# A change to a kernel

A Trainium2 kernel in Tile. Each change is traced through the code before it is run; then its result is given, and at the end why.

## The inputs

From the reference program:

~~~python
D_MODEL = 1024
BATCH = 1
SEQ = 256
DEPTH = 2
D_MIX = D_MODEL
D_RG = D_MIX // 2
RG_BLOCKS = 8
RG_BLOCK_W = D_RG // RG_BLOCKS
CONV_W = 4
RG_C = 8.0
GLA_HEADS = 4
GLA_VD = D_MIX - D_RG
GLA_KD = GLA_VD // 2
GLA_DK = GLA_KD // GLA_HEADS
GLA_DV = GLA_VD // GLA_HEADS
GLA_RANK = 16
GLA_TAU = 16.0
GLA_CHUNK = 64
D_IN = 2 * D_RG + 2 * GLA_KD + 2 * GLA_VD + GLA_RANK
D_FF = 2816
N_EXPERTS = 8
TOP_K = 2
N_DENSE = (DEPTH + 1) // 2
N_MOE = DEPTH // 2
EPS = 1e-6
kernel_name = "hybrid_rglru_gla_moe_adaln_trunk"
_drawn_inputs = setup_inputs
def setup_inputs(seed: int = 0) -> dict:
    key = jax.random.key(seed)
    ks = jax.random.split(key, 32)
    def nrm(k, shape, scale):
        return scale * jax.random.normal(k, shape, jnp.float32)
    a0 = jax.random.uniform(ks[13], (DEPTH, D_RG), jnp.float32, 0.9, 0.999)
    a_root = a0 ** (1.0 / RG_C)
    rg_lambda = jnp.log(a_root) - jnp.log1p(-a_root)
    return {
        "x": nrm(ks[0], (BATCH, SEQ, D_MODEL), 1.0),
        "c": nrm(ks[1], (BATCH, D_MODEL), 1.0),
        "ada_w": nrm(ks[2], (DEPTH, D_MODEL, 6 * D_MODEL), 0.5 * D_MODEL ** -0.5),
        "ada_b": nrm(ks[3], (DEPTH, 6 * D_MODEL), 0.01),
        "norm_mix_g": 1.0 + nrm(ks[4], (DEPTH, D_MODEL), 0.05),
        "norm_ffn_g": 1.0 + nrm(ks[5], (DEPTH, D_MODEL), 0.05),
        "w_in": nrm(ks[6], (DEPTH, D_MODEL, D_IN), D_MODEL ** -0.5),
        "rg_conv_w": nrm(ks[7], (DEPTH, CONV_W, D_RG), CONV_W ** -0.5),
        "rg_conv_b": nrm(ks[8], (DEPTH, D_RG), 0.01),
        "rg_wa": nrm(ks[9], (DEPTH, RG_BLOCKS, RG_BLOCK_W, RG_BLOCK_W), RG_BLOCK_W ** -0.5),
        "rg_ba": nrm(ks[10], (DEPTH, D_RG), 0.01),
        "rg_wx": nrm(ks[11], (DEPTH, RG_BLOCKS, RG_BLOCK_W, RG_BLOCK_W), RG_BLOCK_W ** -0.5),
        "rg_bx": nrm(ks[12], (DEPTH, D_RG), 0.01),
        "rg_lambda": rg_lambda,
        "gla_wg2": nrm(ks[14], (DEPTH, GLA_RANK, GLA_KD), GLA_RANK ** -0.5),
        "gla_bg": nrm(ks[15], (DEPTH, GLA_KD), 0.1),
        "gla_norm_g": 1.0 + nrm(ks[16], (DEPTH, GLA_DV), 0.05),
        "w_out": nrm(ks[17], (DEPTH, D_MIX, D_MODEL), D_MIX ** -0.5),
        "ffn_w1": nrm(ks[18], (N_DENSE, D_MODEL, D_FF), D_MODEL ** -0.5),
        "ffn_w3": nrm(ks[19], (N_DENSE, D_MODEL, D_FF), D_MODEL ** -0.5),
        "ffn_w2": nrm(ks[20], (N_DENSE, D_FF, D_MODEL), D_FF ** -0.5),
        "router_w": nrm(ks[21], (N_MOE, D_MODEL, N_EXPERTS), D_MODEL ** -0.5),
        "moe_w1": nrm(ks[22], (N_MOE, N_EXPERTS, D_MODEL, D_FF), D_MODEL ** -0.5),
        "moe_w3": nrm(ks[23], (N_MOE, N_EXPERTS, D_MODEL, D_FF), D_MODEL ** -0.5),
        "moe_w2": nrm(ks[24], (N_MOE, N_EXPERTS, D_FF, D_MODEL), D_FF ** -0.5),
        "final_g": 1.0 + nrm(ks[25], (D_MODEL,), 0.05),
    }
def setup_inputs(seed=0):
    import zlib
    import numpy as np
    out = dict(_drawn_inputs(seed))
    spreads = {}
    factors = {'rg_conv_b': 4.403, 'rg_ba': 64.0, 'rg_bx': 44.518, 'gla_bg': 3.915, 'gla_norm_g': 3.926}
    for name, (base, spread) in spreads.items():
        noise = np.random.default_rng([zlib.crc32(name.encode()), seed]).standard_normal(out[name].shape)
        drawn = base * np.exp(spread * noise) if base else spread * noise
        out[name] = __import__('jax').numpy.asarray(drawn.astype(out[name].dtype))
    for name, factor in factors.items():
        out[name] = (out[name] * factor).astype(out[name].dtype)
    return out
~~~

## The kernel

This version passes the check below. Parts that the changes do not touch are left out, as marked.

~~~python
from contextlib import ExitStack
import concourse.bass as bass
import concourse.tile as tile
from concourse import mybir
from concourse._compat import with_exitstack
from concourse.masks import make_identity
F32 = mybir.dt.float32
F32R = mybir.dt.float32r
BF16 = mybir.dt.bfloat16
I32 = mybir.dt.int32
AF = mybir.ActivationFunctionType
ALU = mybir.AluOpType
AX = mybir.AxisListType
PSUM = bass.MemoryType.PSUM
P = 128
H = 64
SEQ, D, DEPTH = 256, 1024, 2
NT = SEQ // P
KD = D // P
DFF = 2816
KF = DFF // P
NE = 8
# ... lines 23 to 30 stand in the diff
X_AT = 0
# ... lines 32 to 40 stand in the diff
    off = 0
    for name, n in (
        ("nmg", 16), ("nfg", 16), ("cT", 8), ("convw", 32), ("convb", 8), ("ba", 8),
        ("bx", 8), ("lam", 8), ("bg", 4), ("glag", 2), ("rw", 64), ("ab", 96),
    ):
        _COLS[name] = (off, n)
        off += n
    return off
NCOLS = _plan_cols()
@with_exitstack
def trunk(
    ctx: ExitStack,
# ... lines 53 to 63 left out
    f1: bass.AP,
    f3: bass.AP,
    f2: bass.AP,
    m1: bass.AP,
    m3: bass.AP,
    m2: bass.AP,
    fg: bass.AP,
    out: bass.AP,
):
    nc = tc.nc
    pe, dve, act, pool = nc.tensor, nc.vector, nc.scalar, nc.gpsimd
# ... lines 75 to 82 stand in the diff
    banks = [front.enter_context(tc.tile_pool(name="psa", bufs=4, space=PSUM))]
    uid = [0]
    def nm(s):
        uid[0] += 1
        return f"{s}{uid[0]}"
    def pa():
        return banks[0].tile([P, 512], F32, tag="a", name=nm("pa"))
    def pb():
        return psb.tile([P, 512], F32, tag="b", name=nm("pb"))
    def pm():
        return psm.tile([P, 512], F32, tag="m", name=nm("pm"))
    def const(shape, dt, name, pl=cst):
        return pl.tile(shape, dt, tag=name, name=name)
    BANKS = (pm, pm, pa, pa)
    pools = [rawp]
    once = []
    last_load = []
    def slot():
        if once:
            pl = once.pop(0)
        else:
            pl = pools.pop(0)
            pools.append(pl)
        if callable(pl):
            return pl()
        return pl.tile([P, 2048], F32, tag="raw", name=nm("raw"))
    def load(ap):
        t = slot()
        last_load[:] = [nc.sync.dma_start(t[:], ap)]
        return t
    def split(src, n=1024):
        hi = splp.tile([P, 1024], F32R, tag="whi", name=nm("whi"))
        lo = splp.tile([P, 1024], F32R, tag="wlo", name=nm("wlo"))
        with ExitStack() as order:
            if holds:
                for i in holds.pop(0):
                    order.enter_context(tc.issue_after(i.ins))
            act.activation(hi[:, :n], src, AF.Copy)
            dve.tensor_tensor(lo[:, :n], src, hi[:, :n].bitcast(F32), op=ALU.subtract)
        return hi, lo
    holds = []
    def hold(*plan):
        holds[:] = [behind for n, *behind in plan for _ in range(n)]
    def mm3(ps, l_hi, l_lo, r_hi, r_lo, first, last):
        pe.matmul(ps, l_hi, r_hi, start=first, stop=False)
        pe.matmul(ps, l_hi, r_lo, start=False, stop=False)
        return pe.matmul(ps, l_lo, r_hi, start=False, stop=last)
    cv = const([P, NCOLS], F32, "cv")
    act.dma_start(cv[:], cols)
    xs = const([P, NT, D], F32, "xs")
# ... lines 133 to 143 left out
    cs = const([P, KD], F32, "cs")
    act.activation(cs[:], col("cT", 0, 8), AF.Silu)
    cact = const([P, KD, 32], F32, "cact", pre)
    dve.tensor_copy(cact[:], cs[:].unsqueeze(2).to_broadcast([P, KD, 32]))
# ... lines 148 to 175 left out
    pool.affine_select(cmf[:], cmf[:], pattern=[[1, P]], compare_op=ALU.is_ge, fill=0.0,
                       base=0, channel_multiplier=-1)
# ... lines 178 to 180 left out
    def transpose(o, i):
        return pe.transpose(o, i, ident[:i.shape[0], :i.shape[0]])
    gate_m = const([P, D], F32, "gate_m", pre)
    gate_f = const([P, D], F32, "gate_f")
# ... lines 185 to 188 left out
    def ada(layer, kind, on_dve=True, bank=pb):
        n = ("sh_m", "sc_m", "gt_m", "sh_f", "sc_f", "gt_f").index(kind)
        is_gate = kind[:2] == "gt"
        acc = pre.tile([P, D], F32, tag="acc", name=nm("acc"))
# ... lines 193 to 200 left out
        if not on_dve:
            ps = bank()
# ... lines 203 to 217 left out
        if is_gate:
# ... lines 219 to 221 left out
            dst = gate_m if kind == "gt_m" else gate_f
# ... lines 223 to 229 left out
        else:
            r = P
            if on_dve:
                r = 64
                ps = pm()
# ... lines 235 to 239 left out
            tp = pm()
            for b in range(4):
                transpose(tp[:, b * P:b * P + r], row[:r, b * P:(b + 1) * P])
            tv = tp[:].rearrange("p (b i h c) -> p c i h b", i=2, h=2, c=32)[:, 0]
# ... lines 244 to 256 left out
        queue.extend([g, 4] for g in slices)
    def left():
        return sum(n for _, n in queue)
# ... lines 260 to 262 left out
        for _ in range(n):
# ... lines 264 to 283 left out
    def norm(kind, layer, h_hi, h_lo, alone=False):
        turned = []
# ... lines 286 to 299 left out
        def modulate():
            a, b = mod["sc_" + kind, layer], mod["sh_" + kind, layer]
            marks = []
            for j in range(4):
                tv = turned[j][:].rearrange("p (k t) -> p k t", k=2)
                h = pre.tile([P, 2, SEQ], F32, tag="h32", name=nm("h32"), bufs=2)
                for kk in range(2):
                    k = 2 * j + kk
                    ai = act.activation(h[:, kk, :], tv[:, kk, :], AF.Identity, bias=b[:, k:k + 1],
                                        scale=a[:, k:k + 1])
                o = slice(2 * j, 2 * j + 2)
                dve.tensor_copy(h_hi[:, o, :], h[:])
                di = dve.tensor_tensor(h_lo[:, o, :], h[:], h_hi[:, o, :].bitcast(F32), op=ALU.subtract)
# ... lines 313 to 322 left out
    def stationary_pair(ps, unit, h_hi, h_lo):
        parts = [split(unit[:, 0:1024]), split(unit[:, 1024:2048])]
        pv = ps.rearrange("p (b t) -> p b t", b=2)
        for b in range(2):
            for k in range(KD):
                hi, lo = parts[k // 4]
# ... lines 329 to 334 left out
    def residual(units, l_hi, l_lo, gate, block, n_fill=0, keep=0):
        acc = [[pb(), pb()], [pa(), pa()]]
        n = 2 * len(units)
        def add(k0, parts, t, c):
            for i, (hi, lo) in enumerate(parts):
                k = k0 + i
                last = mm3(acc[t][c][:], l_hi[:, k, t * P:(t + 1) * P], l_lo[:, k, t * P:(t + 1) * P],
                           hi[:, c * 512:(c + 1) * 512], lo[:, c * 512:(c + 1) * 512], k == 0, k == n - 1)
            return last
# ... lines 344 to 353 left out
        parts = parts_of(len(units) - 2) + parts_of(len(units) - 1)
# ... lines 355 to 363 left out
    def mixer(layer, fills, h_hi, h_lo, after_norm, next_block):
        with (tc.tile_pool(name=f"mix{layer}", bufs=1) as mp,
              tc.tile_pool(name=f"mid{layer}", bufs=1, side="right", reuse_waits="tile") as md):
# ... lines 367 to 465 left out
            tp = pm()
            tv = tp[:].rearrange("p (t b c) -> p t b c", t=2, b=2)
# ... lines 468 to 486 left out
            def natural(u0, dst, func):
                ps = [pa(), pa()]
                for i in range(2):
                    w = load_fill(win[layer, u0 + i], fills[u0 + i])
                    for j in range(2):
                        hi, lo = split(w[:, j * 1024:(j + 1) * 1024])
# ... lines 493 to 501 left out
            vg = cst.tile([P, NT, D], F32, tag="xn", name=nm("vg"))
# ... lines 503 to 521 left out
            for i in range(2):
                ps = pa()
# ... lines 524 to 560 left out
            for b in range(2):
                tp = pm()
                tv = tp[:].rearrange("p (h t) -> p h t", h=2)
# ... lines 564 to 572 left out
    def dense(layer, per_unit, h_hi, h_lo, next_block):
        fill(AT_DENSE)
        with tc.tile_pool(name="ffn", bufs=1) as fp:
            a_hi = fp.tile([P, KF, SEQ], F32R, tag="a_hi", name="a_hi")
            a_lo = fp.tile([P, KF, SEQ], F32R, tag="a_lo", name="a_lo")
            for u in range(11):
                p1, p3 = pa(), pa()
# ... lines 580 to 588 left out
            last = residual([f2[i] for i in range(11)], a_hi, a_lo, gate_f, next_block(), n_fill=1, keep=LATE_ADA)
# ... lines 590 to 592 left out
    def router_set():
        layer = DEPTH - 1
        A, B = mod["sc_f", layer], mod["sh_f", layer]
# ... lines 596 to 605 left out
    def router_block():
        rwa, lb = ready["rwa"], ready["lb"]
        l = const([P, NT, NE], F32, "l")
        xT = cst.tile([P, KD, SEQ], F32, tag="xn", name="xT")
# ... lines 610 to 612 left out
        def block(t, c):
# ... lines 614 to 617 left out
            tp = pm()
            tv = tp[:].rearrange("p (k s) -> p k s", k=4)
# ... lines 620 to 634 left out
    def experts():
        A, B = mod["sc_f", DEPTH - 1], mod["sh_f", DEPTH - 1]
        l, rss = ready["l"], ready["rss"]
        front.close()
        banks[:] = [ctx.enter_context(tc.tile_pool(name=n, bufs=b, space=PSUM, reuse_waits="tile"))
                    for n, b in (("psi", 3), ("pso", 1))]
        ep = ctx.enter_context(tc.tile_pool(name="moe", bufs=1, reuse_waits="tile"))
        def et(shape, name, dt=F32, bufs=1):
            return ep.tile(shape, dt, tag=name, name=nm(name), bufs=bufs)
        more = ctx.enter_context(tc.tile_pool(name="more", bufs=MORE, side="right", reuse_waits="tile"))
        first = ctx.enter_context(ExitStack())
        ahead = first.enter_context(tc.tile_pool(name="ahead", bufs=AHEAD, side="right", reuse_waits="tile"))
        once.extend([ahead] * AHEAD + [more] * MORE + [rawp] * RAW_BUFS)
        once.append(lambda: cst.tile([P, 2048], F32, tag="xn", name=nm("raw")))
        once.append(lambda: et([P, 2048], "big"))
        pools[:] = [more] * MORE + [rawp] * RAW_BUFS
        t_hi, t_lo = et([P, NT, D], "t_hi", F32R), et([P, NT, D], "t_lo", F32R)
        tri8 = et([P, NE, NE], "tri8")
        pool.memset(tri8[:], 1.0)
        pool.affine_select(tri8[:], tri8[:], pattern=[[1, NE], [-1, NE]], compare_op=ALU.is_gt, fill=0.0,
                           base=0, channel_multiplier=0)
        gt_, eq_ = et([P, NT, NE, NE], "gt_"), et([P, NT, NE, NE], "eq_")
        le = l[:].unsqueeze(3).to_broadcast([P, NT, NE, NE])
        lj = l[:].unsqueeze(2).to_broadcast([P, NT, NE, NE])
        dve.tensor_tensor(eq_[:], lj, le, op=ALU.is_equal)
        dve.tensor_tensor(eq_[:], eq_[:], tri8[:].unsqueeze(1).to_broadcast([P, NT, NE, NE]), op=ALU.mult)
        dve.tensor_tensor(gt_[:], lj, le, op=ALU.is_gt)
        dve.tensor_tensor(gt_[:], gt_[:], eq_[:], op=ALU.add)
        rank = et([P, NT, NE], "rank")
        dve.tensor_reduce(rank[:], gt_[:], axis=AX.X, op=ALU.add)
        sel = et([P, NT, NE], "sel")
        dve.tensor_scalar(sel[:], rank[:], 2.0, None, op0=ALU.is_lt)
        selb = et([P, NT, NE], "selb", BF16)
        dve.tensor_copy(selb[:], sel[:])
        mx = et([P, NT], "mx")
        dve.tensor_reduce(mx[:], l[:], axis=AX.X, op=ALU.max)
        gates = et([P, NT, NE], "gates")
        dve.tensor_tensor(gates[:], l[:], mx[:].unsqueeze(2).to_broadcast([P, NT, NE]), op=ALU.subtract)
        expd = act.activation(gates[:], gates[:], AF.Exp)
        dve.tensor_tensor(gates[:], gates[:], sel[:], op=ALU.mult)
        den = et([P, NT], "den")
        dve.tensor_reduce(den[:], gates[:], axis=AX.X, op=ALU.add)
        dve.reciprocal(den[:], den[:])
        dve.tensor_tensor(gates[:], gates[:], den[:].unsqueeze(2).to_broadcast([P, NT, NE]), op=ALU.mult)
        tri, oneb = et([P, P], "tri", BF16), et([P, P], "oneb", BF16)
        pool.memset(tri[:], 1.0)
        pool.affine_select(tri[:], tri[:], pattern=[[1, P]], compare_op=ALU.is_gt, fill=0.0,
                           base=0, channel_multiplier=-1)
        pool.memset(oneb[:], 1.0)
        pp = pm()
# ... lines 685 to 688 left out
        pos = et([P, NT, NE], "pos")
        dve.scalar_tensor_tensor(pos[:], pv, 1.0, sel[:], op0=ALU.add, op1=ALU.mult)
        iota_i = et([P, 2, P], "h32", I32, bufs=2)[:, 0, :]
        pool.iota(iota_i, pattern=[[1, P]], base=1, channel_multiplier=0)
        iota = et([P, P], "iota")
        dve.tensor_copy(iota[:], iota_i)
        def turned(oh, dt):
            tp = pm()
            tv = tp[:, :SEQ].rearrange("p (t s) -> p t s", t=NT)
            for t in range(NT):
                transpose(tv[:, t, :], oh[:, t, :].bitcast(F32))
            o = et([P, NT, P], "oht", dt, bufs=4)
            act.activation(o[:], tv, AF.Copy)
            return o
        idx_i = et([P, NE], "idx_i", I32)
# ... lines 704 to 712 stand in the diff
            o = et([P, NE], name)
            m, eq = placed["m"], placed["eq"]
            dve.tensor_tensor(eq[:], m[:], src.unsqueeze(1).to_broadcast(sq), op=ALU.mult)
            dve.tensor_reduce(o[:], eq[:], axis=AX.X, op=ALU.add)
            return o
        def place():
            cnt_ps = pm()
            for t in range(NT):
                pe.matmul(cnt_ps[:, :NE], oneb[:], selb[:, t, :], start=(t == 0), stop=(t == NT - 1))
            cnt, key = et([P, NE], "cnt"), et([P, NE], "key")
            act.activation(cnt[:], cnt_ps[:, :NE], AF.Copy)
            pool.tensor_scalar(key[:], cnt[:], float(NE), None, op0=ALU.mult)
            pool.tensor_tensor(key[:], key[:], idx[:], op=ALU.subtract)
            pool.memset(key[:, 0:1], 2.0 * SEQ * NE)
            kj, ke = key[:].unsqueeze(1).to_broadcast(sq), key[:].unsqueeze(2).to_broadcast(sq)
            m, eq = (ep.tile(sq, F32, tag=n_, name=nm(n_)) for n_ in ("pm_", "pe_"))
            def summed(v):
                for n_ in (4, 2, 1):
                    pool.tensor_tensor(v[:, :, :n_], v[:, :, :n_], v[:, :, n_:2 * n_], op=ALU.add)
                return v[:, :, 0]
            pool.tensor_tensor(m[:], kj, ke, op=ALU.subtract)
            pool.tensor_scalar(m[:], m[:], 0.0, 1.0, op0=ALU.max, op1=ALU.min)
            rank = summed(m)
            pool.tensor_tensor(eq[:], rank.unsqueeze(1).to_broadcast(sq), idx[:].unsqueeze(2).to_broadcast(sq),
                               op=ALU.subtract)
            pool.tensor_tensor(eq[:], eq[:], eq[:], op=ALU.mult)
            pool.tensor_scalar(eq[:], eq[:], 1.0, -1.0, op0=ALU.min, op1=ALU.mult)
            pool.tensor_scalar(m[:], eq[:], 1.0, None, op0=ALU.add)
            pool.tensor_tensor(eq[:], m[:], idx[:].unsqueeze(1).to_broadcast(sq), op=ALU.mult)
            number_i = et([P, NE], "number_i", I32)
            pool.tensor_copy(number_i[:], summed(eq))
            placed.update(m=m, eq=eq, cnt=cnt, number=number_i)
        def place_rest():
            for name, src in (("pos", pos), ("gates", gates)):
                placed[name] = [by_place(src[:, t, :], f"{name}_p{t}") for t in range(NT)]
            over_f = by_place(placed["cnt"][:], "over_f")
            dve.tensor_tensor(over_f[:], over_f[:], cap[:], op=ALU.is_gt)
            over = et([P, NE + 1], "over", I32)
            dve.tensor_copy(over[:, :NE], over_f[:])
            most = et([P, 1], "most")
            dve.tensor_reduce(most[:], over_f[:], axis=AX.X, op=ALU.max)
            dve.tensor_copy(over[:, NE:], most[:])
            past = et([P, NT, NE], "past")
            for t in range(NT):
                dve.tensor_tensor(past[:, t, :], placed["pos"][t][:], cap[:], op=ALU.subtract)
            placed.update(past=past, over=over)
        def of_place(w_, p, u):
            if p and p not in ids:
                with tc.issue_after(last_load[0].ins):
                    ids[p] = nc.values_load(placed["number"][0:1, p:p + 1], engines=(mybir.EngineType.SP,),
                                            min_val=0, max_val=NE - 1)
# ... lines 764 to 792 stand in the diff
                    dve.tensor_scalar(r32[:], rss[t][:], 32.0, None, op0=ALU.mult)
                    with ExitStack() as order:
                        if t == NT - 1:
                            order.enter_context(tc.issue_after(ready["xT"].ins))
                            order.enter_context(tc.issue_after(ohi.ins))
                        act.activation(t_hi[:, t, :], xs[:, t, :], AF.Copy, scale=r32[:])
# ... lines 799 to 982 stand in the diff
                for i in range(2):
# ... lines 984 to 990 stand in the diff
        def steps(p):
            for c in range(6):
                a = inner(p, c)
                def rest_of(c=c, a=a):
# ... lines 995 to 1001 stand in the diff
                    if c == 5 and not wide_place(p) and (p - WIDE) % 2 and p + 1 < NE:
                        prepare(tuple(range(p + 1, min(p + 3, NE))))
                yield rest_of
            acc = None
# ... lines 1006 to 1011 stand in the diff
                            last_gain()
                yield rest_of
        def all_steps(places):
            for p in places:
                yield from steps(p)
        prepare((0,))
        streams = [all_steps(range(WIDE)), all_steps(range(WIDE, NE))]
        left_over = None
        for i in map(int, TURNS):
            rest_of = next(streams[i])
            if left_over:
                left_over()
            left_over = rest_of
        left_over()
        fgt = aa["fgt"]
        fin = et([P, NT, D], "big")
        def last_norm():
            for t in range(NT):
                for c in range(2):
                    square(t, c)
                rs = rms(t)
# ... lines 1033 to 1101 stand in the diff
        return norm(kind, layer, *hs[kind, layer], alone)
    hs = {}
    put(ada(0, "sh_m", *ON[7]), ada(0, "sc_m", *ON[7]))
    fill(X_AT)
    nc.sync.dma_start(xs[:], x.rearrange("(b p) d -> p b d", p=P))
    block, modulate = fresh("m", 0, True)
    for t in range(NT):
        for c in range(2):
            block(t, c)
    rest()
    modulate()
# ... lines 1113 to 1120 left out
def _layouts(np, a):
# ... lines 1122 to 1125 left out
    def k_units(w, cols):
        w = w.reshape(KD, P, -1, 256)
# ... lines 1128 to 1133 left out
    cols = np.concatenate([
# ... lines 1135 to 1137 left out
        a["router_w"][0].reshape(KD, P, NE).transpose(1, 0, 2).reshape(P, KD * NE),
# ... lines 1139 to 1151 left out
    return {
        "x": f(a["x"].reshape(SEQ, D)),
        "cols": f(cols),
        "ada_w": f(a["ada_w"].reshape(DEPTH, 4, 2, P, 6, D).transpose(0, 4, 1, 3, 2, 5).reshape(DEPTH, 6, 4, P, 2 * D)),
        "ada_b": f(a["ada_b"]),
        "win": np.stack([win_units(w) for w in a["w_in"]]),
        "winf": f(a["w_in"][:, :, 2560:].reshape(DEPTH, KD, P, 16).transpose(0, 2, 1, 3).reshape(DEPTH, P, P)),
# ... lines 1159 to 1165 left out
        "m1": np.stack([moe_units(w) for w in a["moe_w1"][0]]),
        "m3": np.stack([moe_units(w) for w in a["moe_w3"][0]]),
# ... lines 1168 to 1170 left out
def kernel(**inputs):
# ... lines 1172 to 1179 left out
    for name, a in laid.items():
        arrays[f"in_{name}_dram"] = a
        args.append(nc.dram_tensor(f"in_{name}_dram", a.shape, _mybir.dt.from_np(a.dtype), kind="ExternalInput").ap())
    args.append(nc.dram_tensor("out_0_dram", (SEQ, D), F32, kind="ExternalOutput").ap())
# ... lines 1184 to 1187 left out
~~~

## The check

Each version is built for the chip and then run in the instruction-level simulator with its race detector on. The run must end, and the outputs must be finite and agree with the reference within bounds. A version can fail by a data race, a semaphore race, a deadlock, NaN or inf, wrong values, a read of memory that it has not written, or a refusal by the build. The simulator fills memory that was never written with NaN and refuses most reads of bytes that still belong to an earlier tile. Tile gives a tile its slot at its first write; tiles of one tag take their slots in the order in which the code first writes them, while other ready work may be reordered; a deadlock over slots is found when the kernel is built. The race detector takes semaphore waits and drains, with what follows from them, as order. Queue order serves between TensorE's matmuls and transposes, except in the row-tile case below; on another engine it does not order a compute instruction's write after an earlier compute instruction's read, whatever the distance. It also counts as data races, when nothing orders them, two engines on one PSUM bank and 32-partition quadrant, reads included; two matmuls from different row tiles of one tiling mode into one bank and quadrant; and two Pool instructions in which different Q7 cores both read or both write the same 16 partitions, the cores being counted from each operand's start partition. A wait on an engine's compute instruction covers its earlier compute instructions. Most reads of SBUF or PSUM bytes last written under another tensor's name are refused, padding included.

## Change 1, to the kernel above

~~~diff
--- before.py
+++ after.py
@@ -23,8 +23,8 @@
 EPS = 1e-6
 TAU = 16.0
 RAW_BUFS = 6
-MORE = 4
-AHEAD = 3
+MORE = 7
+AHEAD = 2
 SPLIT_BUFS = 5
 HOLD_N = {0: (1, 0, 0, 0, 3), "f": (0,), 1: (2, 0, 0, 0, 2)}
 LATE_ADA = 0
@@ -32,9 +32,9 @@
 AT_DENSE = 4
 ON = ((False,), (False,), (True,), (True,), (True,), (True,), (False,), (False,), (False,), (True,))
 FILLS = ((2, 1, 1, 1, 1, 1, 1, 1, 1, 2), (0, 0, 1, 3, 0, 0, 0, 0, 0, 0))
-HOLD_E = (0, 2, 1, 1, 1)
+GROUPS = ((64, 32), (64, 64), (64, 32), (64,), (64,), (64,), (64,), (32,))
+SLOTS = tuple(sum(g) for g in GROUPS)
 WIDE = 3
-Q = 32
 TURNS = "00000" + "110" * 18 + "10" * 4 + "11111"
 _COLS = {}
 def _plan_cols():
@@ -75,8 +75,8 @@
     cst = ctx.enter_context(tc.tile_pool(name="cst", bufs=1))
     wk = ctx.enter_context(tc.tile_pool(name="wk", bufs=2))
     rawp = ctx.enter_context(tc.tile_pool(name="rawp", bufs=RAW_BUFS))
-    splp = ctx.enter_context(tc.tile_pool(name="splp", bufs=SPLIT_BUFS))
     front = ctx.enter_context(ExitStack())
+    splp = front.enter_context(tc.tile_pool(name="splp", bufs=SPLIT_BUFS))
     pre = front.enter_context(tc.tile_pool(name="pre", bufs=1))
     psb = ctx.enter_context(tc.tile_pool(name="psb", bufs=2, space=PSUM))
     psm = ctx.enter_context(tc.tile_pool(name="psm", bufs=2, space=PSUM))
@@ -704,9 +704,8 @@
         pool.iota(idx_i[:], pattern=[[1, NE]], base=0, channel_multiplier=0)
         idx, cap = et([P, NE], "idx"), et([P, NE], "cap")
         pool.tensor_copy(idx[:], idx_i[:])
-        pool.memset(cap[:, :WIDE], float(P))
-        pool.memset(cap[:, WIDE:NE - 1], float(H))
-        pool.memset(cap[:, NE - 1:], float(Q))
+        for p in range(NE):
+            pool.memset(cap[:, p:p + 1], float(SLOTS[p]))
         sq = [P, NE, NE]
         placed, ids = {}, {}
         def by_place(src, name):
@@ -764,29 +763,21 @@
             return w_[0, u] if p == 0 else w_[bass.ds(ids[p], 1), u].rearrange("o p n -> (o p) n")
         def wide_place(p):
             return p < WIDE
-        def slots(p):
-            return P if wide_place(p) else H if p < NE - 1 else Q
         def gate_of(p, t):
             return (gates[:, t, 0:1] if p == 0 else placed["gates"][t][:, p:p + 1])
+        def one_hot(dst, p, t, lo, n):
+            slot_of = pos[:, t, 0:1] if p == 0 else placed["pos"][t][:, p:p + 1]
+            return dve.tensor_scalar(dst, iota[:, lo:lo + n].unsqueeze(1).to_broadcast([P, dst.shape[1], n]), slot_of,
+                                     None, op0=ALU.is_equal)
         xe = {}
         def prepare(places):
-            oh = et([P, NT, 2, P], "oh", F32R)
-            at = {}
-            for i, p in enumerate(places):
-                n = slots(p)
-                lo_ = i * P + (0 if i else P - n)
-                at[p] = lo_, lo_ + n
+            n = sum(SLOTS[p] for p in places)
+            oh = et([P, NT, P], "oh", F32R)
+            at = 0
+            for p in places:
                 for t in range(NT):
-                    slot_of = pos[:, t, 0:1] if p == 0 else placed["pos"][t][:, p:p + 1]
-                    if wide_place(p):
-                        ohi = dve.tensor_scalar(oh[:, t, i, :], iota[:], slot_of, None, op0=ALU.is_equal)
-                    else:
-                        ohi = dve.tensor_scalar(oh[:, t, i, :].rearrange("p (i s) -> p i s", s=n),
-                                                iota[:, :n].unsqueeze(1).to_broadcast([P, P // n, n]), slot_of, None,
-                                                op0=ALU.is_equal)
-            base, end = at[places[0]][0], at[places[-1]][1]
-            n = end - base
-            marks = []
+                    ohi = one_hot(oh[:, t:t + 1, at:at + SLOTS[p]], p, t, 0, SLOTS[p])
+                at += SLOTS[p]
             if places[0] == 0:
                 for t in range(NT):
                     r32 = et([P, 1], f"r32_{t}")
@@ -799,184 +790,118 @@
                         dve.scalar_tensor_tensor(t_lo[:, t, :], xs[:, t, :], r32[:], t_hi[:, t, :].bitcast(F32),
                                                  op0=ALU.mult, op1=ALU.subtract)
                 place()
-            xs_of = {}
             for p in places:
-                if wide_place(p):
-                    xs_of[p] = et([P, KD, P], "x_hi", F32R), et([P, KD, P], "x_lo", F32R)
-                else:
-                    xs_of[p] = et([P, KD, slots(p)], "x_n", bufs=2), None
+                xe[p] = (et([P, KD, SLOTS[p]], "x_w") if wide_place(p) else et([P, KD, SLOTS[p]], "x_n", bufs=2))
             for k in range(0, KD, 2):
                 gp = pm()
                 gv = gp[:, :2 * n].rearrange("p (k s) -> p k s", k=2)
                 for kk in range(2):
                     for i, src in enumerate((t_hi, t_lo)):
                         for t in range(NT):
-                            pe.matmul(gv[:, kk, :], src[:, t, (k + kk) * P:(k + kk + 1) * P],
-                                      oh[:, t].rearrange("p i s -> p (i s)")[:, base:end],
+                            pe.matmul(gv[:, kk, :], src[:, t, (k + kk) * P:(k + kk + 1) * P], oh[:, t, :n],
                                       start=(i + t == 0), stop=(i + t == NT))
+                at = 0
                 for p in places:
-                    r = slice(at[p][0] - base, at[p][1] - base)
-                    x_hi, x_lo = xs_of[p]
-                    dst = et([P, 2, P], "h32", bufs=2)[:] if wide_place(p) else x_hi[:, k:k + 2, :]
                     for kk in range(2):
-                        ai = act.activation(dst[:, kk, :], gv[:, kk, r], AF.Identity,
-                                            bias=B[:, k + kk:k + kk + 1], scale=A[:, k + kk:k + kk + 1])
-                    if not wide_place(p):
-                        continue
-                    dve.tensor_copy(x_hi[:, k:k + 2, :], dst)
-                    di = dve.tensor_tensor(x_lo[:, k:k + 2, :], dst, x_hi[:, k:k + 2, :].bitcast(F32),
-                                           op=ALU.subtract)
-                    marks.append((ai, di))
-            if places[0] == 0:
-                hold((HOLD_E[0],), (HOLD_E[1], expd, ohi), *((n_, *m) for n_, m in zip(HOLD_E[2:], marks)))
-            for i, p in enumerate(places):
-                xe[p] = (*xs_of[p], turned(oh[:, :, i, :], F32R))
-        aa = {}
-        def turn(p, c, a):
+                        act.activation(xe[p][:, k + kk, :], gv[:, kk, at:at + SLOTS[p]], AF.Identity,
+                                       bias=B[:, k + kk:k + kk + 1], scale=A[:, k + kk:k + kk + 1])
+                    at += SLOTS[p]
+        aa, late = {}, []
+        def groups(p):
+            lo = 0
+            for m in GROUPS[p]:
+                yield lo, m, H // m
+                lo += m
+        def spread(p):
+            aa["oht", p] = []
+            for lo, m, _ in groups(p):
+                oh = et([P, NT, P], "ohs", F32R)
+                for t in range(NT):
+                    one_hot(oh[:, t, :].rearrange("p (i s) -> p i s", s=m), p, t, lo, m)
+                aa["oht", p].append(turned(oh, F32R))
+        def turn(p, c, parts):
             n = 4 if c < 5 else 2
-            tp = pm()
-            tv = tp[:].rearrange("p (b s) -> p b s", b=4)
-            for b in range(n):
-                ti = transpose(tv[:, b, :], a[:, b * P:(b + 1) * P])
             o = slice(4 * c, 4 * c + n)
-            if not aa:
+            if "pool" not in aa:
                 first.close()
-                ap_ = ctx.enter_context(tc.tile_pool(name="inner", bufs=1, side="right", reuse_waits="tile"))
-                aa["pool"] = ap_
-            if c == 0 and wide_place(p):
-                for h in ("a_hi", "a_lo"):
-                    aa[h] = aa["pool"].tile([P, KF, P], F32R, tag=h, name=nm(h))
-            if not wide_place(p):
-                m = slots(p)
-                if c == 0:
-                    aa["a_n"] = et([P, KF, m], "big")
+                aa["pool"] = ctx.enter_context(tc.tile_pool(name="inner", bufs=1, side="right", reuse_waits="tile"))
+            if c == 0:
+                shape = [P, KF, SLOTS[p]]
+                aa["a", p] = (aa["pool"].tile(shape, F32, tag="a_w", name=nm("a_w")) if wide_place(p)
+                              else et(shape, "big"))
+            for (lo, m, js), a in zip(groups(p), parts):
+                dst = aa["a", p][:, o, lo:lo + m]
+                tp = pm()
+                tv = tp[:].rearrange("p (b s) -> p b s", b=4)
+                for b in range(n):
+                    ti = transpose(tv[:, b, :], a[:, b * P:(b + 1) * P])
                 g = wk.tile([P, 4, m], F32, tag="s", name=nm("g"))
-                if m == H:
-                    act.activation(g[:, :n, :], tv[:, :n, :H], AF.Silu)
-                    dve.tensor_tensor(aa["a_n"][:, o, :], g[:, :n, :], tv[:, :n, H:], op=ALU.mult)
-                    return
-                both = wk.tile([P, 4, 2, m], F32, tag="s", name=nm("q"))
-                tq = tv.rearrange("p b (i j s) -> p b i j s", i=2, j=2)
-                act.activation(both[:, :n], tq[:, :n, :, 0, :], AF.Copy)
-                dve.tensor_tensor(both[:, :n], both[:, :n], tq[:, :n, :, 1, :], op=ALU.add)
-                ai = act.activation(g[:, :n, :], both[:, :n, 0, :], AF.Silu)
-                di = dve.tensor_tensor(aa["a_n"][:, o, :], g[:, :n, :], both[:, :n, 1, :], op=ALU.mult)
-                aa["late"] = ti, ai, di
-                return
-            a_hi, a_lo = aa["a_hi"], aa["a_lo"]
-            aa["last"] = act.activation(a_hi[:, o, :], tv[:, :n, :], AF.Copy)
-            dve.tensor_tensor(a_lo[:, o, :], tv[:, :n, :], a_hi[:, o, :].bitcast(F32), op=ALU.subtract)
-        def inner_narrow(p, c):
-            x_n = xe[p][0]
-            m = slots(p)
-            js = H // m
-            ps = pa()
+                if js == 1:
+                    ai = act.activation(g[:, :n, :], tv[:, :n, :H], AF.Silu)
+                    di = dve.tensor_tensor(dst, g[:, :n, :], tv[:, :n, H:], op=ALU.mult)
+                else:
+                    both = wk.tile([P, 4, 2, m], F32, tag="s", name=nm("q"))
+                    tq = tv.rearrange("p b (i j s) -> p b i j s", i=2, j=2)
+                    act.activation(both[:, :n], tq[:, :n, :, 0, :], AF.Copy)
+                    dve.tensor_tensor(both[:, :n], both[:, :n], tq[:, :n, :, 1, :], op=ALU.add)
+                    ai = act.activation(g[:, :n, :], both[:, :n, 0, :], AF.Silu)
+                    di = dve.tensor_tensor(dst, g[:, :n, :], both[:, :n, 1, :], op=ALU.mult)
+                late[:] = ti, ai, di
+        def inner(p, c):
+            pss = [pa() for _ in GROUPS[p]]
             n = 512 if c < 5 else 256
             nk = 4 if c < 5 else KD
             for h in range(KD // nk):
-                w1, w3 = (load(of_place(w_, p, 2 * c + h)) for w_ in (m1, m3))
-                for kk in range(nk):
-                    k = nk * h + kk
-                    for i, w in enumerate((w1, w3)):
-                        r = H * i + m * (k % js)
-                        pe.matmul(ps[r:r + m, :n], x_n[:, k, :], w[:, kk * n:(kk + 1) * n],
-                                  start=(k < js), stop=(k >= KD - js))
-            a = wk.tile([P, 512], F32, tag="s", name=nm("s"))
-            act.activation(a[:, :n], ps[:, :n], AF.Copy)
-            return a
-        def inner(e, c):
-            if not wide_place(e):
-                return inner_narrow(e, c)
-            x_hi, x_lo, _ = xe[e]
-            p1, p3 = pa(), pa()
-            if c < 5:
-                n = 512
-                for h in range(2):
-                    for ps, w_ in ((p1, m1), (p3, m3)):
-                        w = load(of_place(w_, e, 2 * c + h))
-                        for j in range(2):
-                            hi, lo = split(w[:, j * 1024:(j + 1) * 1024])
-                            for kk in range(2):
-                                k = 4 * h + 2 * j + kk
-                                mm3(ps[:], x_hi[:, k, :], x_lo[:, k, :], hi[:, kk * 512:(kk + 1) * 512],
-                                    lo[:, kk * 512:(kk + 1) * 512], k == 0, k == KD - 1)
-            else:
-                n = 256
-                for ps, w_ in ((p1, m1), (p3, m3)):
-                    w = load(of_place(w_, e, 10))
-                    for j in range(2):
-                        hi, lo = split(w[:, j * 1024:(j + 1) * 1024])
-                        for kk in range(4):
-                            k = 4 * j + kk
-                            mm3(ps[:, :n], x_hi[:, k, :], x_lo[:, k, :], hi[:, kk * n:(kk + 1) * n],
-                                lo[:, kk * n:(kk + 1) * n], k == 0, k == KD - 1)
-            a = wk.tile([P, 512], F32, tag="s", name=nm("s"))
-            act.activation(a[:, :n], p1[:, :n], AF.Silu)
-            dve.tensor_tensor(a[:, :n], a[:, :n], p3[:, :n], op=ALU.mult)
-            return a
-        def outer(e, units, acc):
-            if not wide_place(e):
-                m = slots(e)
-                js = H // m
-                acc = acc or banks[1].tile([P, 512], F32, tag="o", name=nm("po"))
-                for u in units:
-                    w = load(of_place(m2, e, u))
+                ws = [load(of_place(w_, p, 2 * c + h)) for w_ in (m1, m3)]
+                for kk in range(0, nk, 2):
+                    for (lo, m, js), ps in zip(groups(p), pss):
+                        for k1 in (kk, kk + 1):
+                            k = nk * h + k1
+                            for i, w in enumerate(ws):
+                                r = H * i + m * (k % js)
+                                pe.matmul(ps[r:r + m, :n], xe[p][:, k, lo:lo + m], w[:, k1 * n:(k1 + 1) * n],
+                                          start=(k < js), stop=(k >= KD - js))
+            parts = []
+            for ps in pss:
+                a = wk.tile([P, 512], F32, tag="sw" if wide_place(p) else "sn", name=nm("s"),
+                            bufs=4 if wide_place(p) else 2)
+                act.activation(a[:, :n], ps[:, :n], AF.Copy)
+                parts.append(a)
+            return parts
+        def outer(p, units, accs):
+            accs = accs or ([pb() for _ in GROUPS[p]] if wide_place(p)
+                            else [banks[1].tile([P, 512], F32, tag="o", name=nm("po"))])
+            for u in units:
+                w = load(of_place(m2, p, u))
+                for (lo, m, js), acc in zip(groups(p), accs):
                     for i in range(2):
                         k = 2 * u + i
                         for c in range(2):
                             r = H * c + m * (k % js)
-                            pe.matmul(acc[r:r + m, :], aa["a_n"][:, k, :],
+                            pe.matmul(acc[r:r + m, :], aa["a", p][:, k, lo:lo + m],
                                       w[:, i * 1024 + c * 512:i * 1024 + (c + 1) * 512],
                                       start=(k < js), stop=(k >= KF - js))
-                return acc
-            acc = acc or [pb(), pb()]
-            def add(k, part, c):
-                s = slice(c * 512, (c + 1) * 512)
-                mm3(acc[c][:], aa["a_hi"][:, k, :], aa["a_lo"][:, k, :], part[0][:, s], part[1][:, s],
-                    k == 0, k == KF - 1)
-            for u in units:
-                w = load(of_place(m2, e, u))
-                parts = [split(w[:, i * 1024:(i + 1) * 1024]) for i in range(2)]
-                if u < 10:
-                    for i in range(2):
-                        for c in range(2):
-                            add(2 * u + i, parts[i], c)
-                else:
-                    for c in range(2):
-                        for i in range(2):
-                            add(2 * u + i, parts[i], c)
-            return acc
-        def scatter(e, acc):
-            oht = xe[e][2]
+            return accs
+        def scatter(p, accs):
             ob = cst.tile([P, NT, D], F32R, tag="xn", name=nm("ob"))
-            def parts(i, src, gate):
+            parts = []
+            for i, acc in enumerate(accs):
                 o_hi, o_lo = ob[:, i, 0:512], ob[:, i, 512:1024]
                 o = wk.tile([P, 512], F32, tag="s", name=nm("o"))
-                dve.tensor_tensor(o[:], src, gate, op=ALU.mult)
+                dve.tensor_tensor(o[:], acc[:], aa["gate_n"][:], op=ALU.mult)
                 act.activation(o_hi, o[:], AF.Copy)
                 dve.tensor_tensor(o_lo, o[:], o_hi.bitcast(F32), op=ALU.subtract)
-                return o_hi, o_lo
-            def add(c, t, sp):
-                s = slice(c * 512, (c + 1) * 512)
-                dve.scalar_tensor_tensor(xs[:, t, s], sp[:], gate_of(e, t), xs[:, t, s], op0=ALU.mult, op1=ALU.add)
-            if wide_place(e):
-                for c in range(2):
-                    o_hi, o_lo = parts(c, acc[c][:], gate_f[:, c * 512:(c + 1) * 512])
-                    for t in range(NT):
-                        sp = pm()
-                        pe.matmul(sp[:], oht[:, t, :], o_hi, start=True, stop=False)
-                        pe.matmul(sp[:], oht[:, t, :], o_lo, start=False, stop=True)
-                        add(c, t, sp)
-                return
-            o_hi, o_lo = parts(0, acc[:], aa["gate_n"][:])
+                parts.extend((aa["oht", p][i], o_) for o_ in (o_hi, o_lo))
             for t in range(NT):
-                sp = [b() for b in ((pa, pa) if t and e == NE - 1 else (pm, pm))]
-                for i, o in enumerate((o_hi, o_lo)):
+                sp = [b() for b in ((pa, pa) if t and p == NE - 1 else (pm, pm))]
+                for i, (oht, o) in enumerate(parts):
                     for c in range(2):
                         r = slice(H * c, H * c + H)
-                        pe.matmul(sp[c][:], oht[r, t, :], o[r], start=(i == 0), stop=(i == 1))
+                        pe.matmul(sp[c][:], oht[r, t, :], o[r], start=(i == 0), stop=(i == len(parts) - 1))
                 for c in range(2):
-                    add(c, t, sp[c])
+                    s = slice(c * 512, (c + 1) * 512)
+                    dve.scalar_tensor_tensor(xs[:, t, s], sp[c][:], gate_of(p, t), xs[:, t, s],
+                                             op0=ALU.mult, op1=ALU.add)
         def gate_halves(behind):
             gn = aa["gate_n"] = et([P, 512], "gate_n")
             with tc.issue_after(behind.ins):
@@ -984,7 +909,7 @@
                     r = slice(H * i, H * i + H)
                     act.activation(gn[r], gate_f[r, i * 512:(i + 1) * 512], AF.Copy)
         def last_gain():
-            fgt = aa["pool"].tile([P, NT, D], F32, tag="a_lo", name="fgt")
+            fgt = aa["pool"].tile([P, NT, D], F32, tag="a_w", name="fgt")
             act.dma_start(fgt[:, 0, :], fg.to_broadcast([P, D]))
             act.activation(fgt[:, 1, :], fgt[:, 0, :], AF.Copy, scale=32.0)
             aa["fgt"] = fgt[:, 1, :]
@@ -995,7 +920,7 @@
                     turn(p, c, a)
                     if p == 0 and c == 1:
                         place_rest()
-                        gate_halves(aa["last"])
+                        gate_halves(late[1])
                         prepare((WIDE, WIDE + 1))
                     if c == 5 and wide_place(p) and p + 1 < WIDE:
                         prepare((p + 1,))
@@ -1006,6 +931,8 @@
             for units in ((0, 1, 2, 3), (4, 5, 6, 7), (8, 9, 10)):
                 acc = outer(p, units, acc)
                 def rest_of(u=units[-1], acc=acc):
+                    if u == 7:
+                        spread(p)
                     if u == 10:
                         scatter(p, acc)
                         if p == WIDE - 1:
@@ -1033,69 +960,73 @@
                 dve.scalar_tensor_tensor(fin[:, t, :], xs[:, t, :], rs[:], fgt, op0=ALU.mult, op1=ALU.mult)
                 nc.sync.dma_start(out[t * P:(t + 1) * P, :], fin[:, t, :])
         last_norm()
+        def past_slots(e, begin):
+            oh = et([P, NT, P], "oh")
+            for t in range(NT):
+                dve.tensor_scalar(oh[:, t, :], iota[:], placed["past"][:, t, e:e + 1], -float(begin), op0=ALU.subtract,
+                                  op1=ALU.is_equal)
+            h = et([P, KD, P], "x_w")
+            for q in range(2):
+                gp = pm()
+                gv = gp[:].rearrange("p (k s) -> p k s", k=4)
+                for kk in range(4):
+                    k = 4 * q + kk
+                    for i, src in enumerate((t_hi, t_lo)):
+                        for t in range(NT):
+                            pe.matmul(gv[:, kk, :], src[:, t, k * P:(k + 1) * P].bitcast(F32), oh[:, t, :],
+                                      start=(i + t == 0), stop=(i + t == NT))
+                for kk in range(4):
+                    k = 4 * q + kk
+                    act.activation(h[:, k, :], gv[:, kk, :], AF.Identity, bias=B[:, k:k + 1], scale=A[:, k:k + 1])
+            oht = turned(oh, F32)
+            aT = aa["pool"].tile([P, KF, P], F32, tag="a_w", name=nm("aT"))
+            for c in range(6):
+                n = 512 if c < 5 else 256
+                nk = 4 if c < 5 else 8
+                p1, p3 = pa(), pa()
+                for hh in range(KD // nk):
+                    for ps, w_ in ((p1, m1), (p3, m3)):
+                        w = load(of_place(w_, e, 2 * c + hh))
+                        for kk in range(nk):
+                            k = nk * hh + kk
+                            pe.matmul(ps[:, :n], h[:, k, :], w[:, kk * n:(kk + 1) * n],
+                                      start=(k == 0), stop=(k == KD - 1))
+                a = wk.tile([P, 512], F32, tag="s", name=nm("s"))
+                act.activation(a[:, :n], p1[:, :n], AF.Silu)
+                dve.tensor_tensor(a[:, :n], a[:, :n], p3[:, :n], op=ALU.mult)
+                nb = n // P
+                tp = pm()
+                tv = tp[:].rearrange("p (b s) -> p b s", b=4)
+                for b in range(nb):
+                    transpose(tv[:, b, :], a[:, b * P:(b + 1) * P])
+                act.activation(aT[:, 4 * c:4 * c + nb, :], tv[:, :nb, :], AF.Copy)
+            acc = [pb(), pb()]
+            for u in range(11):
+                w = load(of_place(m2, e, u))
+                for i in range(2):
+                    k = 2 * u + i
+                    for c in range(2):
+                        pe.matmul(acc[c][:], aT[:, k, :], w[:, i * 1024 + c * 512:i * 1024 + (c + 1) * 512],
+                                  start=(k == 0), stop=(k == KF - 1))
+            for c in range(2):
+                s = slice(c * 512, (c + 1) * 512)
+                o = wk.tile([P, 512], F32, tag="s", name=nm("oo"))
+                dve.tensor_tensor(o[:], acc[c][:], gate_f[:, s], op=ALU.mult)
+                for t in range(NT):
+                    sp = pm()
+                    pe.matmul(sp[:], oht[:, t, :], o[:], start=True, stop=True)
+                    dve.scalar_tensor_tensor(xs[:, t, s], sp[:], gate_of(e, t), xs[:, t, s],
+                                             op0=ALU.mult, op1=ALU.add)
         with ExitStack() as order:
-            for i in (*aa["late"], last_load[0]):
+            for i in (*late, last_load[0]):
                 order.enter_context(tc.issue_after(i.ins))
             flag = nc.values_load(placed["over"][0:1, NE:NE + 1], min_val=0, max_val=1)
         with tc.If(flag > 0):
             for e in range(NE):
                 mine = nc.values_load(placed["over"][0:1, e:e + 1], min_val=0, max_val=1)
-                with tc.If(mine > 0):
-                    oh = et([P, NT, P], "oh")
-                    for t in range(NT):
-                        dve.tensor_scalar(oh[:, t, :], iota[:], placed["past"][:, t, e:e + 1], None, op0=ALU.is_equal)
-                    h = et([P, KD, P], "x_hi")
-                    for q in range(2):
-                        gp = pm()
-                        gv = gp[:].rearrange("p (k s) -> p k s", k=4)
-                        for kk in range(4):
-                            k = 4 * q + kk
-                            for i, src in enumerate((t_hi, t_lo)):
-                                for t in range(NT):
-                                    pe.matmul(gv[:, kk, :], src[:, t, k * P:(k + 1) * P].bitcast(F32), oh[:, t, :],
-                                              start=(i + t == 0), stop=(i + t == NT))
-                        for kk in range(4):
-                            k = 4 * q + kk
-                            act.activation(h[:, k, :], gv[:, kk, :], AF.Identity, bias=B[:, k:k + 1], scale=A[:, k:k + 1])
-                    oht = turned(oh, F32)
-                    aT = aa["pool"].tile([P, KF, P], F32, tag="a_hi", name=nm("aT"))
-                    for c in range(6):
-                        n = 512 if c < 5 else 256
-                        nk = 4 if c < 5 else 8
-                        p1, p3 = pa(), pa()
-                        for hh in range(KD // nk):
-                            for ps, w_ in ((p1, m1), (p3, m3)):
-                                w = load(of_place(w_, e, 2 * c + hh))
-                                for kk in range(nk):
-                                    k = nk * hh + kk
-                                    pe.matmul(ps[:, :n], h[:, k, :], w[:, kk * n:(kk + 1) * n],
-                                              start=(k == 0), stop=(k == KD - 1))
-                        a = wk.tile([P, 512], F32, tag="s", name=nm("s"))
-                        act.activation(a[:, :n], p1[:, :n], AF.Silu)
-                        dve.tensor_tensor(a[:, :n], a[:, :n], p3[:, :n], op=ALU.mult)
-                        nb = n // P
-                        tp = pm()
-                        tv = tp[:].rearrange("p (b s) -> p b s", b=4)
-                        for b in range(nb):
-                            transpose(tv[:, b, :], a[:, b * P:(b + 1) * P])
-                        act.activation(aT[:, 4 * c:4 * c + nb, :], tv[:, :nb, :], AF.Copy)
-                    acc = [pb(), pb()]
-                    for u in range(11):
-                        w = load(of_place(m2, e, u))
-                        for i in range(2):
-                            k = 2 * u + i
-                            for c in range(2):
-                                pe.matmul(acc[c][:], aT[:, k, :], w[:, i * 1024 + c * 512:i * 1024 + (c + 1) * 512],
-                                          start=(k == 0), stop=(k == KF - 1))
-                    for c in range(2):
-                        s = slice(c * 512, (c + 1) * 512)
-                        o = wk.tile([P, 512], F32, tag="s", name=nm("oo"))
-                        dve.tensor_tensor(o[:], acc[c][:], gate_f[:, s], op=ALU.mult)
-                        for t in range(NT):
-                            sp = pm()
-                            pe.matmul(sp[:], oht[:, t, :], o[:], start=True, stop=True)
-                            dve.scalar_tensor_tensor(xs[:, t, s], sp[:], gate_of(e, t), xs[:, t, s],
-                                                     op0=ALU.mult, op1=ALU.add)
+                for begin in range(0, (SEQ if e < WIDE else 2 * SEQ // e) - SLOTS[e], P):
+                    with tc.If(mine > 0):
+                        past_slots(e, begin)
             last_norm()
     def fresh(kind, layer, alone=False):
         hs[kind, layer] = wide("wide_hi"), wide("wide_lo")
~~~

### Trace

1. Hunks in order.
 - Constants: `MORE` 4→7, `AHEAD` 3→2. `HOLD_E` and `Q` go; `GROUPS` and `SLOTS` = (96,128,96,64,64,64,64,32) arrive.
 - `splp` moves from `ctx` to `front`, ahead of `pre`.
 - `cap` is filled column by column from `SLOTS`.
 - `one_hot` is added. `prepare` packs places side by side in `oh` [P,NT,P] and writes `x_w` or `x_n` in F32.
 - `groups`, `spread`, `turn`, `inner`, `outer`, `scatter` serve both widths. New tags are `ohs`, `sw` (4), `sn` (2), and `a_w` in place of `a_hi`/`a_lo`.
 - `last_gain` puts `fgt` under tag `a_w`.
 - `steps`: `gate_halves(late[1])`, and `spread(p)` at u == 7.
 - The overflow body becomes `past_slots(e, begin)`, with `h` under `x_w` and `aT` under `a_w`, looped over `begin`.

2. Stream counts. `TURNS` has 5+18+4 = 27 zeros and 36+4+5 = 45 ones, which match 3 and 5 places of 9 steps. Stream 1 first runs at turn 5. By then the leftover of step 1 (p=0, c=1) has run `prepare((WIDE, WIDE + 1))`, so `xe[3]` exists.

3. Does `prepare` fit? Wide places give n = 96, 128, 96. Pairs (3,4) and (5,6) give 128, and (7,) gives 32, so `oh[:, t, :n]` stays within 128. `gp[:, :2 * n]` is at most 256 columns of one bank. Each group in it runs i,t = 00, 01, 10, 11 with start at sum 0 and stop at sum 2. The kk=1 start clears bits only after kk=0 has finished its group, so no sum is lost.

4. `inner` with m=32: js=2, rows r = 64i + 32(k%2), so 0, 32, 64, 96. Each quadrant is started at k=0 or 1 and stopped at k=6 or 7. With m=64, rows 0 and 64 start at k=0 and stop at k=7. The PSUM page of the Trainium skill makes the zero region bank × written quadrants, so these groups do not clear each other. `outer` uses k<js and k>=22-js, again one start per quadrant. All operands are F32 and K is 128.

5. PSUM slots. A wide `inner` takes two `pa` and copies both out before returning; a narrow one takes one. The pool has three. `accs` takes both `pb` for a wide place, and `scatter` frees them before the next wide place's `outer`. Narrow uses the single `pso`. No wait cycle arises here.

6. `wk` slots. Two consecutive wide inners hold 4 `sw` tiles before a `turn` frees two, and bufs is 4. Narrow holds 2 `sn`. In `turn`, `both` is first written before `g`, and both fit tag `s` with two slots; the final multiply frees them before the next group.

7. Slot copies in `spread`. For m=32, `oh` repeats iota[lo:lo+32] four times, so `oht[r]` with 64 rows holds two copies of the 32 slots. They match the two partial sums in `o[r]`, and contraction adds them. For lo=64 the compared values are 65 to 96, matching one-based `pos`. In `scatter`, c=0 and c=1 are different row tiles but write different banks `sp[0]` and `sp[1]`. `oht` has 4 slots against 2+1 live. These values are right.

8. Raw slots. `once` holds 2+7+6+2 = 17 entries, and the first five steps make 20 loads, so all are consumed before turn(3,0) writes `big`. Load 16 uses `xn` and load 17 uses `big`; both are read by `inner(0, 3)` and `inner(0, 4)`, before `scatter(0)` and `turn(3, 0)` need them. `ahead` is popped first and closed at turn(0,0), after 8 loads.

9. Space. In the expert phase `splp` gives back 5×8 = 40 KiB and two 11 KiB tiles become one; `MORE` costs 24 KiB and `sw`/`sn` cost 12 KiB. That is a net fall. `wk` also lives in the front phase, where it may grow by 12 KiB; the tiles of that phase are largely left out, so that total cannot be formed.

10. `past_slots` arithmetic: (iota − past) == −begin means iota = past − begin. Unselected tokens have past = −cap, so iota+cap is positive and never equals −begin. For e=0 the range is 160, begin 0 and 128; for e=3 it is 170−64, begin 0; for e=7 it is 73−32, begin 0. Place e≥1 in descending order cannot exceed 512/e, so coverage is complete.

11. Tag `a_w` has one slot: pool `inner` is opened with `bufs=1`. Its tiles in code order are the wide `a_w` for p = 0, 1, 2, then `fgt`, then each `aT`. Among the wide ones, `turn(p+1, 0)` comes after the last `outer(p)` matmuls, so each is released in time. `fgt` follows `scatter(2)`, after place 2's last reads.

12. Is `fgt` finished when `aT` needs the slot? `aa["fgt"] = fgt[:, 1, :]` is the view read in `last_norm` by `dve.scalar_tensor_tensor(fin[:, t, :], xs[:, t, :], rs[:], fgt, ...)`. `last_norm()` is called twice: once before `past_slots` is defined, and again as the last line of `with tc.If(flag > 0)`. Between them stands `aT = aa["pool"].tile([P, KF, P], F32, tag="a_w", name=nm("aT"))`, first written by `act.activation(aT[:, 4 * c:...], ...)`.

13. A release depends on all accessors of a tile, so `fgt` releases only after the second `last_norm`. That call reads `xs`, which `past_slots` updates with `scalar_tensor_tensor(xs[:, t, s], sp[:], ...)`. `sp` comes from `o`, which comes from `acc`, whose matmuls read `aT`. Thus `aT` waits for the slot of `fgt`; `fgt` waits for the second norm; the second norm waits for `aT`. The old code kept these apart as `a_lo` for `fgt` and `a_hi` for `aT`.

14. Could the runtime branch spare it? The If body is traced and scheduled whether or not `flag` is set, so slot assignment meets the cycle regardless of data. The other reuses there are harmless: `x_w` has no later reader, `fin` keeps `big` alone, and `pools` holds only `more` and `rawp`.

15. Weighing: the slot cycle on `a_w` is certain on every schedule and is met at build. The possible space excess in the front phase is unproven. Matmul groups, slot counts and one-hot arithmetic held. The forecast is a deadlock found when the kernel is built: `aT` cannot take the single `a_w` slot while `fgt` still has the second `last_norm` as reader.

Verdict before the run: it deadlocks (chance of passing: 5 in 100).

### Result

The version deadlocked.

~~~text
DeadlockException: Deadlock detected!
Tile aT1323_8102 (needed by I-8050, BassTileConditionalBlock from kernel.py::1028) is waiting for a slot of tag 'a_w' of pool 'inner' (bufs=1); all of that tag's slots are held by fgt_7858.
If the tiles on a line above must be live at the same time, raise bufs= for their tag or give some of them another tag.
  line 1115, in kernel: with _tile.TileContext(nc, schedule_with_timeline_sim=True) as tc:
~~~

## Trying a fix

Steps 11 to 13 found this fault. `aT1323_8102` is the tile that `past_slots` first writes inside conditional block I-8050; `fgt_7858`, kept for the second `last_norm`, holds the only `a_w` slot (`bufs=1`) of pool `inner`. The repair gives `fgt` storage of its own.

~~~diff
--- before.py
+++ after.py
@@ -910,5 +910,5 @@
                     act.activation(gn[r], gate_f[r, i * 512:(i + 1) * 512], AF.Copy)
         def last_gain():
-            fgt = aa["pool"].tile([P, NT, D], F32, tag="a_w", name="fgt")
+            fgt = aa["pool"].tile([P, NT, D], F32, tag="fgt", name="fgt")
             act.dma_start(fgt[:, 0, :], fg.to_broadcast([P, D]))
             act.activation(fgt[:, 1, :], fgt[:, 0, :], AF.Copy, scale=32.0)
~~~

With tag `fgt` apart, `aT` waits only for place 2's activations and for earlier `aT` tiles, so the cycle is gone. Pool `inner` grows from 11 to 19 KiB per partition, below the 24 KiB that `ahead` took and the 22 KiB that `inner` took before the change; `splp` also leaves 40 KiB against 36 KiB added by `MORE` and `wk`. Space should suffice. A value or race fault in the rewritten expert code, hidden by the failed build, remains the main risk. Chance of passing: 85 in 100.

The patched version passed the check.

The run confirms that a tag of its own for `fgt` removes the slot cycle, that the memory fits and that the rewritten expert code passes the check; the patched version was not run on a chip. The patch cures the fault and adds no order. It gives up only the sharing of `a_w` by `fgt`, for 8 KiB more per partition in pool `inner`. The printed code shows no other place to mend.

## Why change 1 failed

A slot passes to the next tile only after the last access to the tile that holds it. An If does not end a tile's life when code later in its body still reads a view of that tile, even if the branch is never taken at run time. So a tile that is written before an If and still read at its end cannot share a single slot with one first written earlier in that If.

In the kernel before the change, `fgt` had tag `a_lo` and `aT` had `a_hi`, so they never shared a slot.

On a chip. The build stops while the instructions are being ordered, so no program exists and nothing reaches a chip.

The trace in hindsight. The forecast of a deadlock was right. Steps 12 and 13 decided it: the second `last_norm` is a late reader of `fgt`, and `aT` is needed before it on the same slot. Step 11's tile order holds.

Step 9 left the space of the front phase open because its tiles are left out. The patched version keeps the larger `wk` and passed, so that space suffices. `fgt` on its own tag fits as well.

To carry over. When a change moves tiles to one tag that has fewer slots than tiles, list every reader of the tile whose slot is to be reused, views kept in a dictionary and a second call inside an If included, and check that none must run after the first write of the tile that takes that slot.
